# A change to a kernel

A Trainium2 kernel in raw Bass for eight cores. Each change is traced through the code before it is run; then its result is given, and at the end why.

## The inputs

From the reference program:

~~~python
D_MODEL = 1024
BATCH = 8
SEQ = 4096
DEPTH = 1
POOL_WIDTH = D_MODEL // 2
POOL_WINDOWS = (2, 4, 8, 16)
POOL_GROUPS = len(POOL_WINDOWS)
POOL_GROUP_DIM = POOL_WIDTH // POOL_GROUPS
HEAD_DIM = 64
ATTN_WIDTH = D_MODEL - POOL_WIDTH
ATTN_HEADS = ATTN_WIDTH // HEAD_DIM
MIX_WIDTH = POOL_WIDTH + ATTN_WIDTH
MOBA_BLOCK = 256
MOBA_TOPK = 3
Q_CHUNK = 128
ROPE_THETA = 10000.0
MEM_LEN = 256
XATTN_HEADS = 4
XATTN_HEAD_DIM = D_MODEL // XATTN_HEADS
D_FF = 2816
CONV_WIDTH = 3
EPS = 1e-6
def setup_inputs(seed: int = 0) -> dict:
    key = jax.random.key(seed)
    ks = jax.random.split(key, 24)
    f32 = jnp.float32
    def nrm(k, shape, scale):
        return jax.random.normal(k, shape, f32) * scale
    def gain(k, shape):
        return 1.0 + 0.1 * jax.random.normal(k, shape, f32)
    L = DEPTH
    return {
        'x': jax.random.normal(ks[0], (BATCH, SEQ, D_MODEL), f32),
        'mem': jax.random.normal(ks[1], (BATCH, MEM_LEN, D_MODEL), f32),
        'norm_mix_g': gain(ks[2], (L, D_MODEL)),
        'w_in': nrm(ks[3], (L, D_MODEL, POOL_WIDTH + 3 * ATTN_WIDTH), D_MODEL ** -0.5),
        'pool_w': nrm(ks[4], (L, POOL_GROUPS, POOL_GROUP_DIM, POOL_GROUP_DIM), POOL_GROUP_DIM ** -0.5),
        'pool_scale': gain(ks[5], (L, POOL_WIDTH)),
        'q_norm_g': gain(ks[6], (L, HEAD_DIM)),
        'k_norm_g': gain(ks[7], (L, HEAD_DIM)),
        'w_out': nrm(ks[8], (L, MIX_WIDTH, D_MODEL), MIX_WIDTH ** -0.5),
        'norm_xattn_g': gain(ks[9], (L, D_MODEL)),
        'norm_mem_g': gain(ks[10], (L, D_MODEL)),
        'w_xq': nrm(ks[11], (L, D_MODEL, D_MODEL), D_MODEL ** -0.5),
        'w_xkv': nrm(ks[12], (L, D_MODEL, 2 * D_MODEL), D_MODEL ** -0.5),
        'xq_norm_g': gain(ks[13], (L, XATTN_HEAD_DIM)),
        'xk_norm_g': gain(ks[14], (L, XATTN_HEAD_DIM)),
        'w_xo': nrm(ks[15], (L, D_MODEL, D_MODEL), D_MODEL ** -0.5),
        'norm_ffn_g': gain(ks[16], (L, D_MODEL)),
        'w_up': nrm(ks[17], (L, D_MODEL, 2 * D_FF), D_MODEL ** -0.5),
        'conv_w': nrm(ks[18], (L, CONV_WIDTH, 2 * D_FF), CONV_WIDTH ** -0.5),
        'conv_b': nrm(ks[19], (L, 2 * D_FF), 0.01),
        'w_down': nrm(ks[20], (L, D_FF, D_MODEL), D_FF ** -0.5),
    }
~~~

## The kernel

This version passes the check below. Parts that the changes do not touch are left out, as marked.

~~~python
from contextlib import ExitStack
import numpy as np
import concourse.bass as bass
import concourse.mybir as mybir
from concourse.bass_utils import run_bass_kernel_spmd
F32 = mybir.dt.float32
BF16 = mybir.dt.bfloat16
AF = mybir.ActivationFunctionType
ALU = mybir.AluOpType
P = 128
T = 512
NT = 8
S = 4096
D = 1024
KC = 8
DFF = 2816
NC = 22
# ... lines 18 to 21 left out
V_GMIX, V_GX, V_GMEM, V_GFFN, V_PSC, V_QG, V_KG, V_XQG, V_XKG, V_CW, V_CB, NV = 0, 8, 16, 24, 32, 36, 37, 38, 40, 42, 174, 218
C_ID, C_ONES, C_BONES, C_TRI, C_ROT, NCB = 0, 128, 256, 384, 512, 640
# ... lines 24 to 47 left out
def together(i):
    a = i + 1
    units = attention_units(a) if a < NT else []
    squares = list(range(KC)) if a + 1 < NT else []
# ... lines 52 to 73 left out
    for n, (e, k0, k1) in enumerate(pieces):
# ... lines 75 to 88 left out
        order.append(("mm", (e, k0, k1)))
# ... lines 90 to 116 left out
def build_program():
# ... lines 118 to 122 left out
    xT = din("xT", [D, S]).rearrange("(c p) t -> p c t", p=P)
    memT = din("memT", [D, 256]).rearrange("(c p) t -> p c t", p=P)
# ... lines 125 to 129 left out
    w_xkv = din("w_xkv", [8, P, 2048])
# ... lines 131 to 133 left out
    pool_w = din("pool_w", [4, P, P]).rearrange("g c d -> c g d")
# ... lines 135 to 137 left out
    cst_d = din("cst", [P, NCB])
    oneh_d = din("oneh", [16, S])
    invc_d = din("invc", [P, 64])
    yT = nc.dram_tensor("yT", [D, S], F32, kind="ExternalOutput").ap().rearrange("(c p) t -> p c t", p=P)
# ... lines 142 to 145 left out
    KR = sb("KR", [P, 2, S], BF16)
    XK = sb("XK", [P, 8, 256], BF16)
    XV = sb("XV", [P, 2, D], BF16)
    WR = sb("WR", [P, SLOTS, 2048], BF16)
    XT = sb("XT", [P, KC, T], F32)
    XS = sb("XS", [P, 4, T], F32)
    OST = sb("OST", [P, 2, T], F32)
    HT = sb("HT", [P, KC, T], BF16)
    HT1 = sb("HT1", [P, KC, T], BF16)
    QTA = sb("QTA", [P, 8, T], BF16)
    MIX = sb("MIX", [P, 8, T], BF16)
    PT = sb("PT", [P, 4, T], BF16)
    R_N = sb("R_N", [P, T], F32)
    R_1 = sb("R_1", [P, T], F32)
    SQX = sb("SQX", [P, 2, T], BF16)
    SCR = sb("SCR", [P, 11744], F32)
    CB = sb("CB", [P, NCB], BF16)
    VEC = sb("VEC", [P, NV], F32)
    PW = sb("PW", [P, 4, P], BF16)
# ... lines 165 to 169 left out
    BB = sb("BB", [P, 320], BF16)
# ... lines 171 to 178 left out
    ACTT = bf(0, NC * T).rearrange("p (c t) -> p c t", c=NC)
# ... lines 180 to 189 left out
    XQ = bf(0, 4096).rearrange("p (c t) -> p c t", c=8)
    XO = bf(2048, 4096).rearrange("p (c t) -> p c t", c=8)
    R2x = [f32(4096 + 512 * j, 512) for j in range(2)]
    RDEN = f32(5120, 512)
    MTF = f32(0, 2048).rearrange("p (c t) -> p c t", c=8)
# ... lines 195 to 202 left out
    SQM = bf(10432, 1024).rearrange("p (s t) -> p s t", s=2)
    SQA = bf(10944, 1024).rearrange("p (s t) -> p s t", s=2)
    IDENT = CB[:, C_ID:C_ID + 128]
    ONES = CB[:, C_ONES:C_ONES + 128]
    BONES = CB[:, C_BONES:C_BONES + 128]
    TRI = CB[:, C_TRI:C_TRI + 128]
    ROTM = CB[:, C_ROT:C_ROT + 128]
    VEPS = EPSV[:, 0:1]
    DD = [nc.alloc_psum_tensor(f"dd{j}", [P, 1024], F32) for j in range(4)]
    PSB = [DD[k // 2][:, (k % 2) * 512:(k % 2 + 1) * 512] for k in range(8)]
    B_O, B_ROT, B_SQ = 4, 6, 7
    def vcol(c):
# ... lines 215 to 222 stand in the diff
    ld_k = [sem(f"ld_k{s}") for s in range(2)]
    ld_w = [sem(f"ld_w{s}") for s in range(SLOTS)]
    pe_sm, pe_mk, pe_mv, pe_s1, pe_qk, pe_sa, pe_rot, pe_gate, pe_v, pe_bias, pe_u, pe_pw, pe_s, pe_o = (
        sem(n) for n in ("pe_sm", "pe_mk", "pe_mv", "pe_s1", "pe_qk", "pe_sa", "pe_rot", "pe_gate", "pe_v", "pe_bias",
                         "pe_u", "pe_pw", "pe_s", "pe_o"))
    pe_wo, pe_ss, pe_xq, pe_sx, pe_xs, pe_xd, pe_xo, pe_xw, pe_up, pe_dn = (
        sem(n) for n in ("pe_wo", "pe_ss", "pe_xq", "pe_sx", "pe_xs", "pe_xd", "pe_xo", "pe_xw", "pe_up", "pe_dn"))
    a_sm, a_rm, a_s1, a_rn1, a_sa, a_r2, a_xsb, a_v, a_bias, a_pt = (
        sem(n) for n in ("a_sm", "a_rm", "a_s1", "a_rn1", "a_sa", "a_r2", "a_xsb", "a_v", "a_bias", "a_pt"))
    a_ss, a_rn, a_sx, a_xr2, a_xpt, a_rden, a_conv, a_tanh = (
        sem(n) for n in ("a_ss", "a_rn", "a_sx", "a_xr2", "a_xpt", "a_rden", "a_conv", "a_tanh"))
    v_init, v_mh, v_mk, v_mv, v_ht1, v_t1, v_t2, v_fin, v_km, v_g, v_bb, v_pl, v_end, v_mix, a_end = (
        sem(n) for n in ("v_init", "v_mh", "v_mk", "v_mv", "v_ht1", "v_t1", "v_t2", "v_fin", "v_km", "v_g", "v_bb",
                         "v_pl", "v_end", "v_mix", "a_end"))
    v_xadd, v_ht, v_xqd, v_xod, v_empty, v_act, v_own = (
        sem(n) for n in ("v_xadd", "v_ht", "v_xqd", "v_xod", "v_empty", "v_act", "v_own"))
    g_add, g_sum, g_mul, g_own = (sem(n) for n in ("g_add", "g_sum", "g_mul", "g_own"))
    loads, first = [], {}
# ... lines 241 to 248 stand in the diff
            for j in range(4):
                weight(("out", i, j), w_out[j], pe_wo, 8 * i + 2 * j + 2)
# ... lines 251 to 261 stand in the diff
        for kind, g in ring_entries(i):
            if kind == "u":
                weight(("u", a, g), w_u[g], pe_u, 4 * a + g + 1)
            if kind == "gate":
                weight(("up", i, g), w_up[g], pe_up, 44 * i + 2 * g + 2)
            if kind == "down":
                for half in range(2):
                    weight(("down", i, 2 * g + half), w_dn[2 * g + half], pe_dn, 16 * i + 2 * g + half + 1)
    def w_slot(n):
        cols = loads[n][0].shape[1]
        return WR[:, n % SLOTS, 0:cols]
    def mask_no(a):
# ... lines 274 to 287 stand in the diff
            sp.dma_start(out=COS, in_=cosT_d[:, a * T:(a + 1) * T]).then_inc(ld_cos, 16)
            sp.dma_start(out=SIN, in_=sinT_d[:, a * T:(a + 1) * T]).then_inc(ld_sin, 16)
        def keys(a, h):
# ... lines 291 to 298 stand in the diff
                if a:
# ... lines 300 to 307 stand in the diff
                                 in_=KN[:, n, :]).then_inc(st_k, 16)
# ... lines 309 to 325 stand in the diff
                    kind, h, kt = units[m]
                    if kind == "single" and kt == 4 * a + 3 and h < 6:
                        sp.wait_ge(pe_s, UNIT0[a] + m + 1)
                        keys(a, h + 2)
                elif what == "square":
                    stage(a + 1, m + 4)
                elif what == "empty" and entries[m][0] == "down":
                    oc = entries[m][1]
                    sp.wait_ge(v_empty, ENTRY0[i] + m + 1)
                    if i + 1 < NT:
                        residual(i + 1, oc)
                    sp.dma_start(out=yT[:, oc, i * T:(i + 1) * T], in_=OST[:, oc % 2, :]).then_inc(st_y[oc % 2], 16)
# ... lines 338 to 347 stand in the diff
            own_n[0] += 1
        def own_wait():
            pool.wait_ge(g_own, own_n[0])
        def load(n):
            if n >= len(loads):
# ... lines 353 to 357 left out
        def refill(*key):
            load(first[key] + SLOTS)
# ... lines 360 to 362 left out
        def middle(i):
            a, main, ahead = i + 1, i >= 0, i + 1 < NT
            if main:
                for j in range(4):
                    refill("out", i, j)
            for n in range(4):
                if ahead:
                    refill("qk", a, n)
                    if n == 2:
                        rope_add(a, 0)
            if ahead:
                rope_add(a, 1)
# ... lines 375 to 380 stand in the diff
            if ahead:
                rope_add(a, 6)
# ... lines 383 to 388 stand in the diff
        def sums(i, g, s):
            a = i + 1
            if s == 0:
                pool.wait_ge(v_empty, ENTRY0[i] + ring_entries(i).index(("u", g)) + 1)
                own(pool.tensor_copy(UB[:, 0:16], UH[:, g, :]))
                own_wait()
            elif s == 1:
                own(pool.tensor_copy(UH[:, g, :], UB[:, 512:528]))
            else:
# ... lines 398 to 402 left out
                    own_wait()
                ins = pool.tensor_tensor(dst[:, lo:528], src[:, lo:528], src[:, lo - sh:528 - sh], op=ALU.add)
                if n == g:
                    ins.then_inc(g_sum, 1)
                else:
# ... lines 408 to 415 stand in the diff
            _, entries, order = together(i)
            for what, m in order:
                if what == "empty":
                    kind, g = entries[m]
                    if kind == "u":
                        refill("u", a, g)
                    elif kind == "val":
                        refill("up", i, g)
                    elif kind == "down":
                        refill("down", i, 2 * g)
                        refill("down", i, 2 * g + 1)
                elif what == "gated":
                    pool.wait_ge(v_empty, ENTRY0[i] + entries.index(("val", m)) + 1)
                    pool.tensor_tensor(VL[m % 2], GA[m % 2], VL[m % 2], op=ALU.mult).then_inc(g_mul, 1)
# ... lines 430 to 436 stand in the diff
            return w_slot(n).rearrange("p (k n) -> p k n", n=128 if key[0] in ("u", "qk", "down") else 256)
        def project(bank, wt, cc, src, k0=0, k1=KC, cols=T):
            for k in range(k0, k1):
# ... lines 440 to 473 stand in the diff
        def added_squares(n, oc, bank):
            pe.wait_ge(a_ss, n + oc + 1)
            pe.matmul(PSB[bank], ONES, SQM[:, oc % 2, :], start=(oc == 0), stop=(oc == 7)).then_inc(pe_ss, 1)
        def qk_project(a, n):
            wt = weights("qk", a, n)
# ... lines 479 to 481 left out
            elif n == 1:
                pe.wait_ge(v_empty, ENTRY0[a - 1])
            else:
                pe.wait_ge(v_t1, 8 * a + n - 1)
            project(4 + n % 2, wt, 0, HT1).then_inc(pe_qk, 1)
        def qk_squares(a, n, main):
            pe.wait_ge(a_sa, 8 * a + n + 1)
            if n == 0:
# ... lines 490 to 495 stand in the diff
        def qk_rotate(a, n):
            pe.wait_ge(a_xsb, 8 * a + n + 1)
            if n:
                pe.wait_ge(v_t2, 8 * a + n)
            pe.matmul(PSB[B_ROT], ROTM, XSB[:, n % 2, :], start=True, stop=True).then_inc(pe_rot, 1)
        def values(a, g, wt):
# ... lines 502 to 506 left out
            for k in range(KC):
                mm = pe.matmul(PSB[4 + g % 2][:, 0:256], HT1[:, k, s * 128:(s + 1) * 128], wt[:, k, :], start=(k == 0),
                               stop=(k == KC - 1))
            mm.then_inc(pe_v, 1)
        def gates(a):
            pe.wait_ge(v_km, a + 1)
            for s in range(4):
                for h in range(8):
                    mm = pe.matmul(PSB[B_ROT][:, s * 128 + h * 16:s * 128 + (h + 1) * 16],
                                   QTA[0:64, h, s * 128:(s + 1) * 128], KM[0:64, h, :], start=True, stop=True)
                mm.then_inc(pe_gate, 1)
        def masks(a, b, main):
            m = mask_no(a)
            pe.wait_ge(v_bb, 4 * m + b // 2 + 1)
            if b == 0:
                pe.wait_ge(a_v, 8 * a + 8)
                if not main:
                    pe.wait_ge(a_r2, 16 * a + 16)
            if b >= 2:
                pe.wait_ge(a_bias, 8 * m + b - 1)
            for hl in range(4):
                h = 4 * (b % 2) + hl
                mm = pe.matmul(PSB[(5, 7)[b % 2]][0:80, hl * 128:(hl + 1) * 128], BB[:, 128 * ((b // 2) % 2) + 16 * h:128 * ((b // 2) % 2) + 16 * h + 80], IDENT,
                               start=True, stop=True)
            mm.then_inc(pe_bias, 1)
        def out_project(i, oc):
# ... lines 533 to 538 left out
            project(oc % 3, weights("out", i, oc // 2) if oc % 2 == 0 else
                    w_slot(first["out", i, oc // 2]).rearrange("p (k n) -> p k n", n=256), oc % 2, MIX).then_inc(pe_wo, 1)
        def xq_project(i, hd):
            wt = weights("xq", i, hd)
            if hd >= 2:
                pe.wait_ge(v_xqd, 8 * i + 2 * (hd - 2) + 2)
            for dc in range(2):
                for k in range(KC):
                    if hd == 0 and dc == 0:
                        pe.wait_ge(v_ht, 16 * i + k + 1)
                    mm = pe.matmul(PSB[2 * (hd % 2) + dc], wt[:, k, dc * 128:(dc + 1) * 128], HT[:, k, :], start=(k == 0),
                                   stop=(k == KC - 1))
                mm.then_inc(pe_xq, 1)
        def xq_squares(i, hd, ahead):
            if ahead:
                pe.wait_ge(a_r2, 16 * (i + 1) + 2 * hd + 7)
            elif hd:
                pe.wait_ge(a_xr2, 8 * i + 2 * hd - 1)
            for dc in range(2):
                pe.wait_ge(a_sx, 8 * i + 2 * hd + dc + 1)
                pe.matmul(PSB[B_SQ], ONES, SQX[:, dc, :], start=(dc == 0), stop=(dc == 1)).then_inc(pe_sx, 1)
        def cross_scores(i, hd):
# ... lines 561 to 563 left out
            for mt in range(2):
                for dc in range(2):
                    mm = pe.matmul(PSB[mt], XK[:, hd * 2 + dc, mt * 128:(mt + 1) * 128], XQ[:, hd * 2 + dc, :],
                                   start=(dc == 0), stop=(dc == 1))
                mm.then_inc(pe_xs, 1)
        def cross_values(i, hd, ahead):
            pe.wait_ge(a_xpt, 8 * i + 2 * hd + 2)
            if hd == 0:
                pe.wait_ge(v_xqd, 8 * i + 8)
                if ahead:
                    pe.wait_ge(a_r2, 16 * (i + 1) + 15)
# ... lines 575 to 578 left out
            for mt in range(2):
                mm = pe.matmul(PSB[2], ONES, PT[:, (2 * hd + mt) % 4, :], start=(mt == 0), stop=(mt == 1))
            mm.then_inc(pe_xd, 1)
            for dch in range(2):
                if hd:
                    pe.wait_ge(v_xod, 8 * i + 2 * hd - 1 + dch)
                for mt in range(2):
                    mm = pe.matmul(PSB[(3, 7)[dch]], XV[:, mt, (hd * 2 + dch) * 128:(hd * 2 + dch + 1) * 128],
                                   PT[:, (2 * hd + mt) % 4, :], start=(mt == 0), stop=(mt == 1))
                mm.then_inc(pe_xo, 1)
        def xo_project(i, oc):
            if oc >= 3:
                pe.wait_ge(v_xadd, 16 * i + 8 + oc - 2)
            wt = weights("xo", i, oc // 2) if oc % 2 == 0 else w_slot(first["xo", i, oc // 2]).rearrange(
                "p (k n) -> p k n", n=256)
            for k in range(KC):
                if oc == 0:
                    pe.wait_ge(v_xod, 8 * i + k + 1)
                mm = pe.matmul(PSB[oc % 3], wt[:, k, (oc % 2) * 128:(oc % 2 + 1) * 128], XO[:, k, :], start=(k == 0),
                               stop=(k == KC - 1))
            mm.then_inc(pe_xw, 1)
        def middle(i):
            a, main, ahead = i + 1, i >= 0, i + 1 < NT
            if main:
                for oc in range(8):
# ... lines 604 to 609 stand in the diff
                added_squares(16 * i, 6, 3)
                added_squares(16 * i, 7, 3)
            if ahead:
                qk_project(a, 1)
                qk_squares(a, 0, main)
                qk_rotate(a, 0)
                qk_project(a, 2)
                qk_squares(a, 1, main)
                qk_project(a, 3)
                qk_rotate(a, 1)
                qk_squares(a, 2, main)
# ... lines 621 to 632 stand in the diff
                qk_rotate(a, 6)
                wt = weights("v", a, 0)
                values(a, 0, wt)
                values(a, 1, wt)
                qk_squares(a, 7, main)
            if main:
                cross_scores(i, 1)
            if ahead:
                qk_rotate(a, 7)
                values(a, 2, wt)
                values(a, 3, wt)
# ... lines 644 to 646 left out
            if ahead:
                wt = weights("v", a, 1)
                values(a, 4, wt)
                values(a, 5, wt)
            if main:
                cross_values(i, 1, ahead)
                cross_scores(i, 3)
            if ahead:
                values(a, 6, wt)
            if main:
# ... lines 657 to 662 stand in the diff
                    xo_project(i, oc)
                    if ahead and a >= 2:
                        if oc == 1:
                            gates(a)
                        if oc >= 4:
# ... lines 668 to 673 left out
        def stretch(i):
# ... lines 675 to 678 left out
            if a < NT:
# ... lines 680 to 684 left out
                else:
                    pe.wait_ge(a_r2, 16 * (a + 1))
            for what, m in order:
                if main and not squared and not (what == "mm" and entries[m[0]][0] == "u"):
# ... lines 689 to 691 left out
                if what == "scores":
# ... lines 693 to 700 left out
                    if kind == "pair":
                        for e in range(2):
                            mm = pe.matmul(sd[:, e * T:(e + 1) * T], KR[0:80, h % 2, (kt + e) * 128:(kt + e + 1) * 128],
                                           QTA[0:80, h, :], start=True, stop=True)
                        mm.then_inc(pe_s, 1)
                    else:
                        q0 = 128 * (kt - 4 * a)
                        pe.matmul(sd[:, q0:T], KR[0:80, h % 2, kt * 128:(kt + 1) * 128], QTA[0:80, h, q0:T], start=True,
                                  stop=False)
                        pe.matmul(sd[:, q0:q0 + 128], IDENT, TRI, start=False, stop=True).then_inc(pe_s, 1)
                elif what == "values":
# ... lines 712 to 720 left out
                    if kind == "pair":
                        for e in range(2):
                            mm = pe.matmul(PSB[B_O], values_and_ones(kt + e, h), PT3[m % 3][:, e * T:(e + 1) * T],
                                           start=(kt + e == 0), stop=False)
                        mm.then_inc(pe_o, 1)
# ... lines 726 to 729 left out
                elif what == "square":
# ... lines 731 to 734 left out
                elif what == "mm":
# ... lines 736 to 740 left out
                    if kind == "u":
                        if k0 == 0:
                            weights("u", a, g)
                        wt = w_slot(first["u", a, g]).rearrange("p (k n) -> p k n", n=128)
                        mm = project(bank, wt, 0, HT1, k0, k1)
                        if k1 == KC:
                            mm.then_inc(pe_u, 1)
                    elif kind == "pw":
                        pe.wait_ge(v_pl, 4 * a + g + 1)
                        pe.matmul(PSB[bank], PW[:, g, :], PL, start=True, stop=True).then_inc(pe_pw, 1)
                    elif kind == "down":
                        for k in range(k0, k1):
                            if k % 11 == 0:
                                wt = weights("down", i, 2 * g + k // 11)
                            else:
                                wt = w_slot(first["down", i, 2 * g + k // 11]).rearrange("p (k n) -> p k n", n=128)
                            if g == 0 and k >= 18:
                                pe.wait_ge(v_act, NC * i + k + 1)
                            elif g == 0 and k == 0:
                                pe.wait_ge(v_act, NC * i + 18)
                            mm = pe.matmul(PSB[bank], wt[:, k % 11, :], ACTT[:, k, :], start=(k == 0), stop=(k == NC - 1))
                            if k % 11 == 10:
                                mm.then_inc(pe_dn, 1)
                    else:
                        if k0 == 0 and kind == "gate":
                            weights("up", i, g)
                        wt = w_slot(first["up", i, g]).rearrange("p (k n) -> p k n", n=256)
                        cc = 0 if kind == "gate" else 1
                        if kind == "gate" and g == 0:
                            for k in range(k0, k1):
                                pe.wait_ge(v_ht, 16 * i + 8 + k + 1)
                                mm = project(bank, wt, cc, HT, k, k + 1)
                        else:
# ... lines 774 to 784 stand in the diff
        act.wait_ge(v_init, 1)
        def inverse_root(dst, acc, mean_of, done, count):
# ... lines 787 to 817 stand in the diff
                act.wait_ge(pe_ss, n + oc - 1)
            act.activation(SQM[:, oc % 2, :], XT[:, oc, :], AF.Square).then_inc(a_ss, 1)
        def norm(i, which, bank):
            act.wait_ge(pe_ss, 16 * i + 8 * which + 8)
            act.wait_ge(v_ht, 16 * i + 8 * which)
            inverse_root(R_N[:], PSB[bank], float(D), a_rn, 4 * i + 2 * which)
        def qk(a, n):
# ... lines 825 to 828 left out
            act.activation(SQA[:, n % 2, :], PSB[4 + n % 2], AF.Square).then_inc(a_sa, 1)
            act.activation(XSB[:, n % 2, :], PSB[4 + n % 2], AF.Copy, scale=vcol(V_KG if n < 4 else V_QG)).then_inc(a_xsb, 1)
        def qk_root(a, n):
# ... lines 832 to 834 left out
            inverse_root(R2s[n % 2], PSB[B_SQ], 64.0, a_r2, 16 * a + 2 * n)
# ... lines 836 to 846 left out
        def xq_squares(i, hd):
            for dc in range(2):
                act.wait_ge(pe_xq, 8 * i + 2 * hd + dc + 1)
                if hd:
                    act.wait_ge(pe_sx, 8 * i + 2 * (hd - 1) + dc + 1)
                elif i + 1 < NT:
                    act.wait_ge(pe_s1, 8 * (i + 2))
                act.activation(SQX[:, dc, :], PSB[2 * (hd % 2) + dc], AF.Square).then_inc(a_sx, 1)
        def xq_root(i, hd):
# ... lines 856 to 858 left out
            inverse_root(R2x[hd % 2], PSB[B_SQ], 256.0, a_xr2, 8 * i + 2 * hd)
        def cross_scores(i, hd):
            for mt in range(2):
                n = 2 * hd + mt
# ... lines 863 to 865 left out
                act.activation(PT[:, n % 4, :], PSB[mt], AF.Exp, scale=1.0 / 16.0).then_inc(a_xpt, 1)
# ... lines 867 to 873 left out
        def middle(i):
            a, main, ahead = i + 1, i >= 0, i + 1 < NT
            if ahead:
                act.wait_ge(pe_s1, 8 * (a + 1))
                if a:
                    act.wait_ge(v_ht1, 8 * a)
                inverse_root(R_1[:], PSB[B_O], float(D), a_rn1, 2 * a)
# ... lines 881 to 886 stand in the diff
                    act.wait_ge(v_act, NC * i)
                qk(a, 0)
            if main:
                norm(i, 0, 3)
# ... lines 891 to 893 left out
                qk(a, 2)
                qk_root(a, 1)
                qk(a, 3)
                qk_root(a, 2)
# ... lines 898 to 908 stand in the diff
                values(a, 0)
                values(a, 1)
                qk_root(a, 7)
            if main:
# ... lines 913 to 941 left out
        def stretch(i):
# ... lines 943 to 947 left out
            for what, m in order:
# ... lines 949 to 956 left out
                elif what == "square":
                    first_norm(a + 1, m)
                elif what == "end":
# ... lines 960 to 964 left out
                elif what == "empty" and entries[m][0] in ("gate", "val"):
# ... lines 966 to 973 left out
                    act.activation(dst, pp, AF.Identity, bias=vcol(V_CB + ch), scale=vcol(V_CW + ch * 3 + 2))
                    act.activation(ZZ[:, ch, :], pp[:, T - 2:T], AF.Copy).then_inc(a_conv, 1)
                elif what == "gated":
                    act.wait_ge(v_empty, ENTRY0[i] + entries.index(("gate", m)) + 1)
# ... lines 978 to 984 stand in the diff
            middle(i)
            stretch(i)
    def dve_program(dve):
        own_n = [0]
# ... lines 989 to 993 left out
        dve.wait_ge(ld_sp, 16)
# ... lines 995 to 997 left out
        dve.memset(UH[:].rearrange("p a b -> p (a b)"), 0.0)
        dve.memset(ZC[:].rearrange("p a b -> p (a b)"), 0.0)
        dve.memset(BB[:], 0.0)
        dve.tensor_scalar(VEC[:, V_CW + 66:V_CW + 132], VEC[:, V_CW + 66:V_CW + 132], 0.5, None, op0=ALU.mult)
# ... lines 1002 to 1031 stand in the diff
                if c == 0:
                    dve.wait_ge(a_rn, 4 * i + 2 * which + 2)
                dve.scalar_tensor_tensor(HT[:, c, :], XT[:, c, :], vcol((V_GFFN if which else V_GX) + c), R_N[:],
                                         op0=ALU.mult, op1=ALU.mult).then_inc(v_ht, 1)
        def add(i, which, oc):
            if which == 0:
                dve.wait_ge(ld_x[oc], 16 * (i + 1))
            dve.wait_ge(pe_xw if which else pe_wo, 8 * i + oc + 1)
            dve.tensor_tensor(XT[:, oc, :], PSB[oc % 3], XT[:, oc, :], op=ALU.add).then_inc(v_xadd, 1)
        def t1(a, n):
            if n == 0:
                dve.wait_ge(ld_cos, 16 * (a + 1))
                dve.wait_ge(ld_sin, 16 * (a + 1))
# ... lines 1045 to 1047 left out
            dve.scalar_tensor_tensor(T1s[n % 2], PSB[4 + n % 2], vcol(V_KG if n < 4 else V_QG), COS, op0=ALU.mult,
                                     op1=ALU.mult).then_inc(v_t1, 1)
        def t2(a, n):
            dve.wait_ge(pe_rot, 8 * a + n + 1)
            dve.tensor_tensor(T2s[n % 2], PSB[B_ROT], SIN, op=ALU.mult).then_inc(v_t2, 1)
        def fin(a, n):
            T1, R2 = T1s[n % 2], R2s[n % 2]
            dve.wait_ge(g_add, 8 * a + n + 1)
            dve.wait_ge(a_r2, 16 * a + 2 * n + 2)
            if n == 0 and a:
                dve.wait_ge(st_k, 64 * a)
            if n == 4 and a:
                dve.wait_ge(pe_s, UNIT0[a])
            for par in range(2):
                if n < 4:
                    x, z = 256 * par, 256 * par + 256
                    last = dve.scalar_tensor_tensor(KN[:, n, x:z], T1[:, x:z], 1.0, R2[:, x:z], op0=ALU.mult, op1=ALU.mult,
                                                    accum_out=KMF[:, n, par:par + 1])
                else:
                    h, lo, hi = 2 * (n % 4) + par, 64 * par, 64 * par + 64
                    last = dve.tensor_tensor(QTA[0:64, h, :], T1[lo:hi, :], R2[lo:hi, :], op=ALU.mult)
# ... lines 1069 to 1095 left out
        def xqd(i, hd):
            dve.wait_ge(a_xr2, 8 * i + 2 * hd + 2)
            for dc in range(2):
                dve.scalar_tensor_tensor(XQ[:, 2 * hd + dc, :], PSB[2 * (hd % 2) + dc], vcol(V_XQG + dc), R2x[hd % 2],
                                         op0=ALU.mult, op1=ALU.mult).then_inc(v_xqd, 1)
        def xod(i, hd):
            dve.wait_ge(a_rden, 8 * i + 2 * hd + 2)
            if hd == 0 and i + 1 < NT:
                dve.wait_ge(st_k, 64 * (i + 2))
            for dch in range(2):
                dve.wait_ge(pe_xo, 8 * i + 2 * hd + dch + 1)
                dve.tensor_tensor(XO[:, 2 * hd + dch, :], PSB[(3, 7)[dch]], RDEN, op=ALU.mult).then_inc(v_xod, 1)
        def middle(i):
            a, main, ahead = i + 1, i >= 0, i + 1 < NT
            for c in range(KC):
# ... lines 1111 to 1114 left out
            if not ahead:
                norm(i, 0, range(8))
                for hd in range(4):
                    xqd(i, hd)
                for hd in range(4):
                    xod(i, hd)
                for oc in range(8):
# ... lines 1122 to 1127 stand in the diff
            t1(a, 1)
            t2(a, 0)
            if main:
                norm(i, 0, (2, 3))
            fin(a, 0)
# ... lines 1133 to 1135 left out
            t2(a, 1)
            fin(a, 1)
            t1(a, 3)
            t2(a, 2)
            fin(a, 2)
# ... lines 1141 to 1146 stand in the diff
                if hd == 0:
# ... lines 1148 to 1153 stand in the diff
                for oc in range(8):
                    add(i, 1, oc)
                    if a >= 2 and 1 <= oc < 5:
                        masks(a, oc - 1)
                norm(i, 1, range(8))
        def stretch(i):
# ... lines 1160 to 1162 left out
            def emptied(e):
# ... lines 1164 to 1171 left out
                elif kind == "pw":
# ... lines 1173 to 1175 left out
                    dve.tensor_scalar(MIX[:, g, :], pp, vcol(V_PSC + g), None, op0=ALU.mult).then_inc(v_empty, 1)
                elif kind == "down":
# ... lines 1178 to 1180 left out
                    dve.tensor_tensor(OST[:, g % 2, :], pp, XT[:, g, :], op=ALU.add).then_inc(v_empty, 1)
                else:
# ... lines 1183 to 1186 left out
                    own(dve.scalar_tensor_tensor(A[:, 1:T], pp[:, 0:T - 1], vcol(V_CW + ch * 3 + 1), A[:, 1:T], op0=ALU.mult,
                                                 op1=ALU.add))
                    own_wait()
                    own(dve.scalar_tensor_tensor(A[:, 2:T], pp[:, 0:T - 2], vcol(V_CW + ch * 3), A[:, 2:T], op0=ALU.mult,
# ... lines 1191 to 1194 left out
            def carry():
                cw = VEC[:, V_CW:V_CW + 132].rearrange("p (c j) -> p c j", j=3)
                dve.wait_ge(v_empty, e0 + entries.index(("val", NC - 1)) + 1)
                own(dve.tensor_tensor(ZT[:, 0, :], ZZ[:, :, 0], cw[:, :, 0], op=ALU.mult))
                own(dve.tensor_tensor(ZT[:, 1, :], ZZ[:, :, 1], cw[:, :, 1], op=ALU.mult))
                own_wait()
                own(dve.tensor_tensor(ZC[:, :, 0], ZT[:, 0, :], ZT[:, 1, :], op=ALU.add))
                own(dve.tensor_tensor(ZC[:, :, 1], ZZ[:, :, 1], cw[:, :, 0], op=ALU.mult))
                own_wait()
            def pooled(g):
# ... lines 1205 to 1209 left out
                last = dve.scalar_tensor_tensor(PL, src[:, 16:528], 1.0 / w, UB[:, 16:528], op0=ALU.mult, op1=ALU.subtract)
                if a == 0:
                    own(last)
                    if g == 0:
                        dve.wait_ge(ld_sp, 32)
                    own(dve.tensor_tensor(TMP16, src[:, 16:32], INVC[:, g * 16:(g + 1) * 16], op=ALU.mult))
# ... lines 1216 to 1218 left out
            for what, m in order:
                if what == "empty":
                    emptied(m)
                elif what == "act":
                    dve.wait_ge(a_tanh, NC * i + m + 1)
                    dve.wait_ge(g_mul, NC * i + m + 1)
                    dve.scalar_tensor_tensor(ACTT[:, m, :], TH, 1.0, VL[m % 2], op0=ALU.add,
                                             op1=ALU.mult).then_inc(v_act, 1)
                elif what == "pooled":
                    pooled(m)
                elif what == "end":
# ... lines 1230 to 1234 left out
                elif what == "rec":
                    x, z = 256 * (m % 2), 256 * (m % 2) + 256
                    if m % 2 == 0:
                        dve.wait_ge(a_end, 8 * a + m + 2)
                    own(dve.reciprocal(DN[:, x:z], DN[:, x:z]))
                elif what == "mix":
# ... lines 1241 to 1247 stand in the diff
    sp_program(nc.sync)
    pool_program(nc.gpsimd)
    pe_program(nc.tensor)
    act_program(nc.scalar)
    dve_program(nc.vector)
# ... lines 1253 to 1288 left out
def kernel(x, mem, norm_mix_g, w_in, pool_w, pool_scale, q_norm_g, k_norm_g, w_out,
           norm_xattn_g, norm_mem_g, w_xq, w_xkv, xq_norm_g, xk_norm_g, w_xo,
# ... lines 1291 to 1296 left out
    vecs[:, V_GMIX:V_GMIX + 8] = f(norm_mix_g)[0].reshape(8, P).T
# ... lines 1298 to 1304 left out
    vecs[:, V_XKG:V_XKG + 2] = f(xk_norm_g)[0].reshape(2, P).T
# ... lines 1306 to 1311 left out
    wup = f(w_up)[0].reshape(D, 2, NC, P).transpose(0, 2, 1, 3).reshape(D, 2 * DFF)
# ... lines 1313 to 1316 left out
    shared = {
        "w_v": slabs(f(w_in)[0][:, 1536:]), "w_u": thin(f(w_in)[0][:, 0:512]),
        "w_qk": thin(np.concatenate([f(w_in)[0][:, 1024:1536], f(w_in)[0][:, 512:1024]], axis=1)), "w_out": slabs(f(w_out)[0]), "w_xq": slabs(f(w_xq)[0]), "w_xkv": slabs(f(w_xkv)[0]),
        "w_xo": slabs(f(w_xo)[0]), "w_up": slabs(wup), "w_dn": wdn, "pool_w": f(pool_w)[0], "vecs": vecs, "cosT": cosT, "sinT": sinT,
# ... lines 1321 to 1323 left out
    for b in range(B):
        m = dict(shared)
        m["xT"] = np.ascontiguousarray(x[b].T)
        m["memT"] = np.ascontiguousarray(mem[b].T)
# ... lines 1328 to 1331 left out
~~~

## The check

Each version is built for the chip and then run in the instruction-level simulator with its race detector on. The run must end, and the outputs must be finite and agree with the reference within bounds. A version can fail by a data race, a semaphore race, a deadlock, NaN or inf, wrong values, a read of memory that it has not written, or a refusal by the build. The simulator fills memory that was never written with NaN and refuses most reads of bytes that still belong to an earlier tile.

## Change 1, to the kernel above

~~~diff
--- before.py
+++ after.py
@@ -215,8 +215,8 @@
         return VEC[:, c:c + 1]
     def sem(name):
         return es.enter_context(nc.semaphore(name))
-    ld_sp, ld_pool, ld_mem, ld_cos, ld_sin, st_k = (
-        sem(n) for n in ("ld_sp", "ld_pool", "ld_mem", "ld_cos", "ld_sin", "st_k"))
+    ld_sp, ld_cb, ld_pool, ld_mem, ld_cos, ld_sin, st_k = (
+        sem(n) for n in ("ld_sp", "ld_cb", "ld_pool", "ld_mem", "ld_cos", "ld_sin", "st_k"))
     ld_x = [sem(f"ld_x{c}") for c in range(KC)]
     st_y = [sem(f"st_y{s}") for s in range(2)]
     ld_xs = [sem(f"ld_xs{s}") for s in range(4)]
@@ -241,8 +241,6 @@
     def weight(key, src, done, count):
         first[key] = len(loads)
         loads.append((src, done, count))
-    for j in range(8):
-        weight(("xkv", j), w_xkv[j], *((pe_mk, 2 * j + 2) if j < 4 else (pe_mv, 2 * (j - 4) + 2)))
     for i in range(-1, NT):
         a = i + 1
         if i >= 0:
@@ -251,11 +249,16 @@
         for n in range(8):
             if i >= 0 and n >= 4:
                 weight(("xq", i, n - 4), w_xq[n - 4], pe_xq, 8 * i + 2 * (n - 4) + 2)
+            if i < 0 and n >= 4:
+                weight(("xkv", n - 4), w_xkv[n - 4], pe_mk, 2 * (n - 4) + 2)
             if a < NT:
                 weight(("qk", a, n), w_qk[n], pe_qk, 8 * a + n + 1)
         if a < NT:
             for j in range(2):
                 weight(("v", a, j), w_v[j], pe_v, 8 * a + 4 * j + 4)
+        if i < 0:
+            for j in range(4):
+                weight(("xkv", 4 + j), w_xkv[4 + j], pe_mv, 2 * j + 2)
         if i >= 0:
             for j in range(4):
                 weight(("xo", i, j), w_xo[j], pe_xw, 8 * i + 2 * j + 2)
@@ -274,14 +277,13 @@
         return max(a - 2, 0)
     def sp_program(sp):
         sp.dma_start(out=VEC[:], in_=vecs_d).then_inc(ld_sp, 16)
-        sp.dma_start(out=MTF, in_=memT).then_inc(ld_mem, 16)
         def stage(a, n):
             if n >= 4:
                 if n < 12:
                     sp.wait_ge(a_s1, 8 * a + n - 3)
                 else:
                     sp.wait_ge(v_ht1, 8 * a + n - 11)
-            elif a:
+            elif a > 1:
                 sp.wait_ge(v_ht1, 8 * (a - 1) + 5 + n)
             sp.dma_start(out=XS[:, n % 4, :], in_=xT[:, n % 8, a * T:(a + 1) * T]).then_inc(ld_xs[n % 4], 16)
         def rope(a):
@@ -291,8 +293,9 @@
             sp.dma_start(out=KR[0:64, h % 2, 0:(a + 1) * T], in_=keys_d[h, :, 0:(a + 1) * T]).then_inc(ld_k[h % 2], 16)
         def residual(i, oc):
             sp.dma_start(out=XT[:, oc, :], in_=xT[:, oc, i * T:(i + 1) * T]).then_inc(ld_x[oc], 16)
-        for n in range(12):
-            stage(0, n)
+        for oc in range(8):
+            residual(0, oc)
+        sp.dma_start(out=MTF, in_=memT).then_inc(ld_mem, 16)
         for i in range(-1, NT):
             a = i + 1
             if a < NT:
@@ -300,8 +303,9 @@
                     sp.wait_ge(v_pl, 4 * a)
                     sp.wait_ge(v_mix, 4 * a)
                 rope(a)
-                for n in range(12, 16):
-                    stage(a, n)
+                if a:
+                    for n in range(12, 16):
+                        stage(a, n)
                 for n in range(4):
                     sp.wait_ge(v_fin, 8 * a + n + 1)
                     sp.dma_start(out=keys_d[2 * n:2 * n + 2, :, a * T:(a + 1) * T].rearrange("h d t -> (h d) t"),
@@ -309,17 +313,14 @@
                 sp.wait_ge(st_k, 64 * (a + 1))
                 if a:
                     sp.wait_ge(pe_s, UNIT0[a])
-                else:
+                keys(a, 0)
+                keys(a, 1)
+                if a == 0:
                     sp.wait_ge(v_fin, 8)
                     sp.dma_start(out=INVC, in_=invc_d).then_inc(ld_sp, 16)
-                keys(a, 0)
-                keys(a, 1)
             if a + 1 < NT:
                 for n in range(4):
                     stage(a + 1, n)
-            if i < 0:
-                for oc in range(8):
-                    residual(0, oc)
             units, entries, order = together(i)
             for what, m in order:
                 if what == "scores":
@@ -338,10 +339,7 @@
         for s in range(2):
             sp.wait_ge(st_y[s], 16 * 4 * NT)
     def pool_program(pool):
-        pool.dma_start(out=CB[:], in_=cst_d).then_inc(ld_pool, 16)
-        pool.dma_start(out=PW[:], in_=pool_w).then_inc(ld_pool, 16)
-        for s in range(2):
-            pool.dma_start(out=KR[64:80, s, :], in_=oneh_d).then_inc(ld_pool, 16)
+        pool.dma_start(out=CB[:], in_=cst_d).then_inc(ld_cb, 16)
         own_n = [0]
         def own(ins):
             ins.then_inc(g_own, 1)
@@ -375,6 +373,8 @@
             for n in range(4, 8):
                 if main:
                     refill("xq", i, n - 4)
+                else:
+                    refill("xkv", n - 4)
                 if ahead:
                     rope_add(a, n - 2)
                     refill("qk", a, n)
@@ -383,6 +383,9 @@
                 refill("v", a, 0)
                 rope_add(a, 7)
                 refill("v", a, 1)
+            if not main:
+                for j in range(4):
+                    refill("xkv", 4 + j)
             if main:
                 for j in range(4):
                     refill("xo", i, j)
@@ -408,8 +411,9 @@
                     own(ins)
         for n in range(SLOTS):
             load(n)
-        for j in range(8):
-            refill("xkv", j)
+        pool.dma_start(out=PW[:], in_=pool_w).then_inc(ld_pool, 16)
+        for s in range(2):
+            pool.dma_start(out=KR[64:80, s, :], in_=oneh_d).then_inc(ld_pool, 16)
         for i in range(-1, NT):
             a = i + 1
             middle(i)
@@ -430,7 +434,7 @@
                 elif what == "sum":
                     sums(i, *m)
     def pe_program(pe):
-        pe.wait_ge(ld_pool, 16 * 4)
+        pe.wait_ge(ld_cb, 16)
         def weights(*key):
             n = first[key]
             pe.wait_ge(ld_w[n % SLOTS], 16 * (n // SLOTS + 1))
@@ -440,34 +444,33 @@
                 mm = pe.matmul(PSB[bank][:, 0:cols], wt[:, k, cc * 128:(cc + 1) * 128], src[:, k, 0:cols],
                                start=(k == 0), stop=(k == KC - 1))
             return mm
-        def memory():
+        def memory_squares():
             for c in range(KC):
                 pe.wait_ge(a_sm, c + 1)
-                pe.matmul(PSB[7][:, 0:256], ONES, SQM[:, c % 2, 0:256], start=(c == 0), stop=(c == 7)).then_inc(pe_sm, 1)
-            for j in range(4):
-                wt = weights("xkv", j)
-                if j == 0:
-                    pe.wait_ge(v_mh, 8)
-                if j >= 2:
-                    pe.wait_ge(v_mk, 2 * (j - 2) + 2)
-                for dc in range(2):
-                    project(3 * (j % 2) + dc, wt, dc, HT, cols=256).then_inc(pe_mk, 1)
-                for dc in range(2):
-                    pe.wait_ge(a_sm, 8 + 2 * j + dc + 1)
-                    pe.matmul(PSB[3 * (j % 2) + 2][:, 0:256], ONES, SQM[:, dc, 0:256], start=(dc == 0),
-                              stop=(dc == 1)).then_inc(pe_sm, 1)
+                pe.matmul(PSB[3][:, 0:256], ONES, SQM[:, c % 2, 0:256], start=(c == 0), stop=(c == 7)).then_inc(pe_sm, 1)
+        def memory_keys(hd):
+            wt = weights("xkv", hd)
+            if hd == 0:
+                pe.wait_ge(v_mh, 8)
+            if hd >= 2:
+                pe.wait_ge(v_mk, 2 * (hd - 2) + 2)
+            for dc in range(2):
+                project(2 * (hd % 2) + dc, wt, dc, HT, cols=256).then_inc(pe_mk, 1)
+        def memory_key_squares(hd):
+            pe.wait_ge(a_r2, 2 * hd + 7)
+            for dc in range(2):
+                pe.wait_ge(a_sm, 8 + 2 * hd + dc + 1)
+                pe.matmul(PSB[B_SQ][:, 0:256], ONES, SQM[:, dc, 0:256], start=(dc == 0), stop=(dc == 1)).then_inc(pe_sm, 1)
+        def memory_values():
             pe.wait_ge(v_mk, 8)
-            for j in range(4):
-                wt = weights("xkv", 4 + j)
-                for mt in range(2):
-                    g = 2 * j + mt
-                    if g >= 7:
-                        pe.wait_ge(v_mv, g - 6)
-                    for k in range(KC):
-                        mm = pe.matmul(PSB[g % 7][:, 0:256], HT[:, k, mt * 128:(mt + 1) * 128], wt[:, k, :],
-                                       start=(k == 0), stop=(k == 7))
-                    mm.then_inc(pe_mv, 1)
-            pe.wait_ge(v_mv, 8)
+            for g in range(8):
+                wt = weights("xkv", 4 + g // 2) if g % 2 == 0 else wt
+                if g >= 4:
+                    pe.wait_ge(v_mv, g - 3)
+                for k in range(KC):
+                    mm = pe.matmul(PSB[g % 4][:, 0:256], HT[:, k, (g % 2) * 128:(g % 2 + 1) * 128], wt[:, k, :],
+                                   start=(k == 0), stop=(k == 7))
+                mm.then_inc(pe_mv, 1)
         def first_norm(a, c):
             pe.wait_ge(a_s1, 8 * a + c + 1)
             pe.matmul(PSB[B_O], ONES, SQX[:, c % 2, :], start=(c == 0), stop=(c == 7)).then_inc(pe_s1, 1)
@@ -490,6 +493,8 @@
                 pe.wait_ge(v_empty, ENTRY0[a - 1])
             elif n >= 4 and main:
                 pe.wait_ge(a_xr2, 8 * (a - 1) + 2 * (n - 4) + 1)
+            elif n >= 4:
+                pe.wait_ge(a_rm, 2 * (n - 4) + 3)
             else:
                 pe.wait_ge(a_r2, 16 * a + 2 * n - 1)
             pe.matmul(PSB[B_SQ], BONES, SQA[:, n % 2, :], start=True, stop=True).then_inc(pe_sa, 1)
@@ -604,6 +609,8 @@
                     out_project(i, oc)
                     if oc >= 2:
                         added_squares(16 * i, oc - 2, 3)
+            if not main:
+                memory_squares()
             if ahead:
                 qk_project(a, 0)
             if main:
@@ -621,12 +628,16 @@
             for hd in range(4):
                 if main:
                     xq_project(i, hd)
+                else:
+                    memory_keys(hd)
                 if ahead:
                     qk_rotate(a, hd + 2)
                     qk_squares(a, hd + 3, main)
                     qk_project(a, hd + 4)
                 if main:
                     xq_squares(i, hd, ahead)
+                else:
+                    memory_key_squares(hd)
             if main:
                 cross_scores(i, 0)
             if ahead:
@@ -657,6 +668,8 @@
                 cross_values(i, 2, ahead)
             if ahead:
                 values(a, 7, wt)
+            if not main:
+                memory_values()
             if main:
                 cross_values(i, 3, ahead)
                 for oc in range(8):
@@ -774,11 +787,12 @@
                             mm = project(bank, wt, cc, HT, k0, k1)
                         if k1 == KC:
                             mm.then_inc(pe_up, 1)
-        memory()
         for c in range(KC):
             first_norm(0, c)
         for i in range(-1, NT):
             middle(i)
+            if i < 0:
+                pe.wait_ge(ld_pool, 16 * 3)
             stretch(i)
     def act_program(act):
         act.wait_ge(ld_sp, 16)
@@ -787,31 +801,35 @@
             act.activation(dst, acc, AF.Ln, bias=VEPS, scale=1.0 / mean_of).then_inc(done, 1)
             act.wait_ge(done, count + 1)
             act.activation(dst, dst, AF.Exp, scale=-0.5).then_inc(done, 1)
-        def memory():
+        def memory_norm():
             act.wait_ge(ld_mem, 16)
             for c in range(KC):
                 if c >= 2:
                     act.wait_ge(pe_sm, c - 1)
                 act.activation(SQM[:, c % 2, 0:256], MTF[:, c, :], AF.Square).then_inc(a_sm, 1)
             act.wait_ge(pe_sm, 8)
-            inverse_root(R_N[:, 0:256], PSB[7][:, 0:256], float(D), a_rm, 0)
-            for j in range(4):
-                for dc in range(2):
-                    act.wait_ge(pe_mk, 2 * j + dc + 1)
-                    if j:
-                        act.wait_ge(pe_sm, 8 + 2 * (j - 1) + dc + 1)
-                    act.activation(SQM[:, dc, 0:256], PSB[3 * (j % 2) + dc][:, 0:256], AF.Square).then_inc(a_sm, 1)
-                act.wait_ge(pe_sm, 8 + 2 * j + 2)
-                act.wait_ge(v_mk, 2 * j) if j else act.wait_ge(v_mh, 8)
-                inverse_root(R2x[0][:, 0:256], PSB[3 * (j % 2) + 2][:, 0:256], 256.0, a_rm, 2 * j + 2)
+            inverse_root(R_N[:, 0:256], PSB[3][:, 0:256], float(D), a_rm, 0)
+        def memory_key_squares(hd):
+            for dc in range(2):
+                act.wait_ge(pe_mk, 2 * hd + dc + 1)
+                if hd:
+                    act.wait_ge(pe_sm, 8 + 2 * (hd - 1) + dc + 1)
+                act.activation(SQM[:, dc, 0:256], PSB[2 * (hd % 2) + dc][:, 0:256], AF.Square).then_inc(a_sm, 1)
+        def memory_root(hd):
+            act.wait_ge(pe_sm, 8 + 2 * hd + 2)
+            if hd >= 2:
+                act.wait_ge(v_mk, 2 * (hd - 2) + 2)
+            inverse_root(R2x[hd % 2][:, 0:256], PSB[B_SQ][:, 0:256], 256.0, a_rm, 2 * hd + 2)
         def first_norm(a, c):
-            L = 16 * a + c
-            act.wait_ge(ld_xs[c % 4], 16 * (L // 4 + 1))
+            if a:
+                act.wait_ge(ld_xs[c % 4], 16 * ((16 * (a - 1) + c) // 4 + 1))
+            else:
+                act.wait_ge(ld_x[c], 16)
             if c >= 2:
                 act.wait_ge(pe_s1, 8 * a + c - 1)
             elif a >= 2:
                 act.wait_ge(pe_sx, 8 * (a - 1))
-            act.activation(SQX[:, c % 2, :], XS[:, c % 4, :], AF.Square).then_inc(a_s1, 1)
+            act.activation(SQX[:, c % 2, :], XS[:, c % 4, :] if a else XT[:, c, :], AF.Square).then_inc(a_s1, 1)
         def added_squares(i, n, oc):
             act.wait_ge(v_xadd, n + oc + 1)
             if n + oc >= 2:
@@ -881,6 +899,8 @@
             if main:
                 for oc in range(8):
                     added_squares(i, 16 * i, oc)
+            else:
+                memory_norm()
             if ahead:
                 if main:
                     act.wait_ge(v_pl, 4 * a)
@@ -898,11 +918,15 @@
             for hd in range(4):
                 if main:
                     xq_squares(i, hd)
+                else:
+                    memory_key_squares(hd)
                 if ahead:
                     qk_root(a, hd + 3)
                     qk(a, hd + 4)
                 if main:
                     xq_root(i, hd)
+                else:
+                    memory_root(hd)
             if main:
                 cross_scores(i, 0)
             if ahead:
@@ -978,7 +1002,6 @@
                     if m:
                         act.wait_ge(v_act, NC * i + m)
                     act.activation(TH, GA[m % 2], AF.Tanh, scale=0.5).then_inc(a_tanh, 1)
-        memory()
         for c in range(KC):
             first_norm(0, c)
         for i in range(-1, NT):
@@ -1002,30 +1025,28 @@
         dve.tensor_scalar(VEC[:, V_CB + 22:V_CB + 44], VEC[:, V_CB + 22:V_CB + 44], 0.5, None, op0=ALU.mult)
         dve.memset(EPSV[:], EPS).then_inc(v_init, 1)
         dve.wait_ge(v_init, 1)
-        def memory():
-            dve.wait_ge(ld_mem, 16)
+        def memory_norm():
             dve.wait_ge(a_rm, 2)
             for c in range(KC):
                 dve.scalar_tensor_tensor(HT[:, c, 0:256], MTF[:, c, :], vcol(V_GMEM + c), R_N[:, 0:256], op0=ALU.mult,
                                          op1=ALU.mult).then_inc(v_mh, 1)
-            for j in range(4):
-                dve.wait_ge(a_rm, 2 * j + 4)
-                for dc in range(2):
-                    dve.scalar_tensor_tensor(XK[:, 2 * j + dc, :], PSB[3 * (j % 2) + dc][:, 0:256], vcol(V_XKG + dc),
-                                             R2x[0][:, 0:256], op0=ALU.mult, op1=ALU.mult).then_inc(v_mk, 1)
-            for j in range(4):
-                for mt in range(2):
-                    g = 2 * j + mt
-                    dve.wait_ge(pe_mv, g + 1)
-                    dve.tensor_copy(XV[:, mt, j * 256:(j + 1) * 256], PSB[g % 7][:, 0:256]).then_inc(v_mv, 1)
+        def memory_keys(hd):
+            dve.wait_ge(a_rm, 2 * hd + 4)
+            for dc in range(2):
+                dve.scalar_tensor_tensor(XK[:, 2 * hd + dc, :], PSB[2 * (hd % 2) + dc][:, 0:256], vcol(V_XKG + dc),
+                                         R2x[hd % 2][:, 0:256], op0=ALU.mult, op1=ALU.mult).then_inc(v_mk, 1)
+        def memory_values():
+            for g in range(8):
+                dve.wait_ge(pe_mv, g + 1)
+                dve.tensor_copy(XV[:, g % 2, (g // 2) * 256:(g // 2 + 1) * 256], PSB[g % 4][:, 0:256]).then_inc(v_mv, 1)
         def first_norm(a, c):
-            L = 16 * a + 8 + c
             if c == 0:
                 dve.wait_ge(a_rn1, 2 * a + 2)
                 if a:
                     dve.wait_ge(pe_u, 4 * a)
-            dve.wait_ge(ld_xs[c % 4], 16 * (L // 4 + 1))
-            dve.scalar_tensor_tensor(HT1[:, c, :], XS[:, c % 4, :], vcol(V_GMIX + c), R_1[:], op0=ALU.mult,
+            if a:
+                dve.wait_ge(ld_xs[c % 4], 16 * ((16 * (a - 1) + 8 + c) // 4 + 1))
+            dve.scalar_tensor_tensor(HT1[:, c, :], XS[:, c % 4, :] if a else XT[:, c, :], vcol(V_GMIX + c), R_1[:], op0=ALU.mult,
                                      op1=ALU.mult).then_inc(v_ht1, 1)
         def norm(i, which, chunks):
             for c in chunks:
@@ -1122,6 +1143,8 @@
                     add(i, 1, oc)
                 norm(i, 1, range(8))
                 return
+            if not main:
+                memory_norm()
             t1(a, 0)
             if main:
                 norm(i, 0, (0, 1))
@@ -1141,6 +1164,8 @@
             for hd in range(4):
                 if main:
                     xqd(i, hd)
+                else:
+                    memory_keys(hd)
                 t1(a, hd + 4)
                 t2(a, hd + 3)
                 fin(a, hd + 3)
@@ -1148,6 +1173,8 @@
                     key_means(a)
             t2(a, 7)
             fin(a, 7)
+            if not main:
+                memory_values()
             if main:
                 for hd in range(4):
                     xod(i, hd)
@@ -1241,7 +1268,6 @@
                     own_wait()
                     dve.wait_ge(v_end, 8 * a + 2 * m + 2)
                     dve.tensor_tensor(MIX[:, 4 + m, :], OC, DN, op=ALU.mult).then_inc(v_mix, 1)
-        memory()
         for i in range(-1, NT):
             middle(i)
             stretch(i)
~~~

### Trace

1. Hunks in diff order.
 - Semaphores: `ld_cb` is new.
 - Load list: `xkv` 0..3 are interleaved with `qk` 4..7, and `xkv` 4..7 follow `v`, all in round i = -1.
 - SP: staging of block 0 is dropped; `residual(0, oc)` and then `MTF` load first; `stage(1, 0..3)` loses its wait; `INVC` loads after `keys`.
 - Pool: `CB` counts on `ld_cb`; `PW` and the `KR` rows load later on `ld_pool`; `refill("xkv", ...)` is interleaved.
 - PE: `memory()` is split; banks 3, 0..3 and B_SQ=7; semaphores `pe_sm`, `pe_mk`, `pe_mv`; the final `pe.wait_ge(v_mv, 8)` is gone; `ld_pool` is waited before the first `stretch`.
 - ACT and DVE: the same split; `R2x[hd % 2]`; block 0's first norm reads `XT`.

2. Staging. Does `XS` still count right? For a=1, c=0 the target is 16*(0//4+1)=16, the first DMA on slot 0. For c=4 it is 32. DVE at c=0 expects 16*(8//4+1)=48, the third. For a=7, c=0 the target is 16*(96//4+1)=400; six earlier blocks gave 24 DMAs per slot, so this is the 25th. `stage(1, 0..3)` is the first use of each slot, so no wait is needed. `stage(1, 4)` waits `a_s1` 9, still reached because block 0 gives 8. The counts close.

3. Block 0 from `XT`. SP runs `residual(0, oc)`, 16 on each `ld_x[oc]`. ACT waits `ld_x[c]` 16. DVE reads `XT` after `a_rn1` 2, which follows `pe_s1` 8, `a_s1` 8 and all eight loads. The first write over `XT` is `add(0, 0, oc)`, in the next round, after DVE's wait for `pe_wo`. `residual(1, oc)` waits for a `v_empty` of the following stretch. Closed.

4. Constants. PE needs `CB` first, and `pe.wait_ge(ld_cb, 16)` covers it. `PW` and `KR[64:80]` are three DMAs, 48 in total; `pe.wait_ge(ld_pool, 16 * 3)` stands before `stretch(-1)`, whose scores and pooled product read them. `keys` write `KR[0:64]`, other partitions. The casts to BF16 remain on the GpSimd queue, where the Trainium skill puts casting DMAs. `INVC` is the second increment of `ld_sp`, and DVE waits 32 before reading it.

5. Weight ring. The list in round -1 starts with qk0..3, xkv0, qk4, xkv1, qk5, xkv2, qk6, xkv3, qk7, v0, v1, xkv4..7. PE consumes qk0..3, then per hd `memory_keys(hd)` and `qk_project(hd+4)`, then values, then `memory_values`: the same order. Does Pool block? `refill("xkv", 0)` waits for key product 0 (`pe_mk` 2), which needs `v_mh` 8. DVE gives that in `memory_norm`, before `t1(0)`, so nothing there waits for `rope_add(2)`, which comes later on Pool. No cycle.

6. Bank 7. PE's `memory_key_squares(0)` waits `a_r2` 7, the Ln of `qk_root(3)`. `qk_squares(4)` waits `a_rm` 3: norm gave 1 and 2, so 3 is the Ln of `memory_root(0)`. The last, n=7, waits 9, the Ln of `memory_root(3)`. ACT's order is key squares hd, `qk_root(hd+3)`, `qk(hd+4)`, `memory_root(hd)`, which supplies each without a circle.

7. Banks 0..3 for the keys. The norm sum in bank 3 is read before `a_rm` 2, hence before `v_mh` 8, which `memory_keys(0)` awaits. Head 2 reuses banks 0 and 1 after `v_mk` 2. DVE incremented that after `a_rm` 4, which follows `pe_sm` 10 and ACT's squares. `R2x[0]` is rewritten at hd=2 under the same `v_mk` 2. `SQM` at hd>=1 waits `pe_sm` of the previous read; at hd=0, `pe_sm` 8. All ordered.

8. Scratch. `MTF` covers words 0..2047, the place of `XQ`. In later rounds `XQ` is live beside t1, t2 and fin with no `st_k` wait in `xqd`, so `KN` and the rope buffers should lie elsewhere. `SQM` is now live throughout the key loop; its neighbours' definitions (lines 195 to 202) are left out. `SQA` starts at 10944, where `SQM` ends. Nothing printed shows an overlap.

9. `memory_values`. `pe.wait_ge(v_mk, 8)` frees banks 0..3. g=0..3 fill them; g=4 waits `v_mv` 1, g=5 waits 2, g=6 waits 3, g=7 waits `v_mv` 4. So the last four products sit in banks 0, 1, 2, 3, and DVE copies each after `pe_mv` 5..8. `HT` is next written by `norm(0, 0)`, after DVE has seen `pe_mv` 8. `XV` is read in round 0, after later DVE increments. Those close.

10. Who holds PE off banks 0..3 after g=7? The old code closed with `pe.wait_ge(v_mv, 8)`; that line is deleted, and PE's highest count is now `v_mv` 4. After `memory_values`, round -1 has only `ld_pool` 48 and then `stretch(-1)`. Scores need two-bank tiles `sd`, written as `sd[:, q0:T]`. With DD2 holding B_O=4, such tiles come from DD0, DD1 or DD3, and alternating tiles must include banks of 0..3. The line choosing `sd` is left out.

11. Can another wait order it? DVE runs `fin(7)` and then `memory_values()`, so `v_fin` 8 precedes all eight copies. `ld_k` comes through `st_k` and `v_fin`, with the same defect. The u weights come through Pool, which waits for PE products. `a_r2` 16 and ACT's `a_v` say nothing of DVE's copies. Besides `v_mv` itself, a DVE increment made after `memory_values`, such as `v_empty` of the first stretch entry, would cover them, but that entry's own product must be issued by PE first. Lines 675 to 700 are left out; in the old program they had no need of `v_mv`, because it had already reached 8.

12. The access pair is therefore DVE `tensor_copy(XV[...], PSB[g % 4][:, 0:256])`, for a g among 4..7, against PE's first score matmul into the same bank. The Trainium skill's PSUM page says a TensorE write and a VectorE read on one bank and quadrant are not arbitrated and raise an error. The key round trip through DRAM may often separate them in time, but that is delay, not order. In later rounds `xo_project`'s banks are read by DVE's `add`, which signals `v_xadd`; round -1 has no such signal.

13. Weighing. Counts, ring order, banks during the key loop and the new sources all close. The one fault left is the unguarded reuse of banks among 0..3 at the entry to `stretch(-1)`; the unseen `sd` line and stretch waits leave some doubt. The forecast is a data race on PSUM between DVE's last memory-value copies and PE's first scores.

Verdict before the run: it fails with a data race (chance of passing: 25 in 100).

### Result

The version failed with a data race.

~~~text
PsumBankConflict: PSUM bank conflict (core 0): PE WRITE(dd0) and the earlier DVE READ(dd0) both use PSUM bank 0, partitions 0-31, and nothing orders them: the earlier instruction is DVE instruction #72 and engine PE is only synchronized with DVE instructions through #71.
Prior Instruction I-23873 : DVE TensorCopy out=[dt.bfloat16@XV_set+512:[[2048, 128], [1, 256]]] in=[dt.float32@dd0_set:[[1024, 128], [1, 256]]]  update:S[v_mv]++1
Current Instruction I-2861 :  PE Matmult out=[dt.float32@dd0_set:[[1024, 128], [1, 512]]] in=[dt.bfloat16@QTA_set:[[4096, 80], [1, 512]], dt.bfloat16@KR_set:[[8192, 80], [1, 128]]] start_tensor_calc=True stop_tensor_calc=False tile_size=(128, 128) tile_position=(0, 0) 
~~~

## Trying a fix

Step 10 already found this. DVE instruction #72 is the g=4 copy, to `XV` offset 512 from dd0; #71 is g=3, hence PE's `v_mv` 4. The matmul reads `QTA` and `KR`. With `v_mv` 8 before `stretch(-1)` PE waits for all of g=4..7, which cover banks 0..3.

~~~diff
--- before.py
+++ after.py
@@ -794,4 +794,5 @@
             if i < 0:
                 pe.wait_ge(ld_pool, 16 * 3)
+                pe.wait_ge(v_mv, 8)
             stretch(i)
     def act_program(act):
~~~

The eighth `v_mv` follows all copies on DVE, so the scores and round 0's `XV` reads come after them. PE has issued all eight `pe_mv` before it waits, and `fin(7)` needs nothing from the stretch, so no cycle arises. `SQM`, now live beside the key loop, may overlap a scratch tile whose definition is left out, and the stopped run did not show later stages. Passing is likely. Chance of passing: 85 in 100.

The patched version passed the check.

The pass bears out that the missing order was PE's wait for the later copies. The message names only the copy of g=4, so the two runs do not show that each of g=4..7 needed the wait. In the simulator the pass uncovers no second fault; the patched version was not run on a chip. The patch cures the fault. It gives up the overlap of those copies with PE's work in `stretch(-1)`, whichever bank that work uses. The end of `memory_values()` on PE would serve as well.

## Why change 1 failed

The rule comes from the run's message and the Trainium skill's PSUM page: a TensorE write and a VectorE read of one bank and quadrant need an order between them. Before the change, the `pe.wait_ge(v_mv, 8)` that closed `memory()` gave it.

On a chip nothing arbitrates: an overlap raises `PSUM_COLLISION` and corrupts the read, and an early score would replace memory values. How often that happens was not run.

The trace in hindsight. The forecast before the first run was right. Steps 9 to 11 decided it: PE's highest `v_mv` wait was 4, the deleted line asked for 8, and no other printed wait covers the later copies. Step 12's "round -1 has no such signal" holds only of `v_xadd`: each memory-value copy does signal `v_mv`, up to 8, and what was missing is PE's wait for it.

Some rested on unprinted lines: step 5 on the body of `load`, step 8 on the scratch layout, step 10 on the line that picks `sd`, step 11 on the waits of the stretch in lines 675 to 700. Step 12's "may often separate them in time" is a guess: `keys(0, 0)` follows `st_k` 64, which needs only `v_fin` 4, so the reload can land before DVE's `memory_values`.

The failing run settles that a score tile lies in dd0 and that the left-out waits of the stretch do not cover the copy. The pass of the patched version settles, for the simulator, the doubts about scratch and the ring.

To carry over. When a prologue that ended by waiting for all its PSUM reads is spread into a loop, compare the highest count the writer still waits for with the number of reads, and check the next user of those banks.
